# A change to a kernel

A Trainium2 kernel in Tile for eight cores. Each change is traced through the code before it is run; then its result is given, and at the end why.

## The inputs

From the reference program:

~~~python
D_MODEL = 1024
BATCH = 1
SEQ = 128
DEPTH = 2
DEC_BATCH = 1
DEC_SEQ = 512
PAST_LEN = 128
GRID_W = 64
HEAD_DIM = 64
N_HEADS = 8
N_KV_HEADS = 2
GROUP = N_HEADS // N_KV_HEADS
ATTN_W = N_HEADS * HEAD_DIM
KV_W = N_KV_HEADS * HEAD_DIM
WINDOW = 128
BLOCK = 128
HY_W = 512
FILT_EMB = 33
FILT_BANDS = (FILT_EMB - 1) // 2
FILT_HIDDEN = 64
D_FF = 2816
CONV_W = 3
ROPE_BASE = 10000.0
LN_EPS = 1e-5
DEEPNORM_ALPHA = (2 * DEPTH) ** 0.25
DEEPNORM_BETA = (8 * DEPTH) ** -0.25
IN_COLS = ATTN_W + 2 * KV_W + 3 * HY_W + 2 * D_MODEL
SPLITS = [ATTN_W, ATTN_W + KV_W, ATTN_W + 2 * KV_W, ATTN_W + 2 * KV_W + 3 * HY_W,
          ATTN_W + 2 * KV_W + 3 * HY_W + D_MODEL]
kernel_name = 'hybrid_dit_swa_hyena_deepnorm_step'
~~~

The reference program's inputs, by name, type and shape, before any split over the cores:

~~~text
x_prompt: bfloat16 [1, 128, 1024]
x_sample: bfloat16 [1, 512, 1024]
cache_k: bfloat16 [1, 2, 128, 2, 64]
cache_v: bfloat16 [1, 2, 128, 2, 64]
c: bfloat16 [1, 1024]
c_ctx: bfloat16 [1024]
w_ada: bfloat16 [2, 1024, 6144]
b_ada: bfloat16 [2, 6144]
w_in: bfloat16 [2, 1024, 4352]
attn_sink: bfloat16 [2, 8]
hy_conv_w: bfloat16 [2, 3, 1536]
hy_conv_b: bfloat16 [2, 1536]
filt_w1: bfloat16 [2, 33, 64]
filt_b1: bfloat16 [2, 64]
filt_freq1: bfloat16 [2, 64]
filt_w2: bfloat16 [2, 64, 64]
filt_b2: bfloat16 [2, 64]
filt_freq2: bfloat16 [2, 64]
filt_w3: bfloat16 [2, 64, 1024]
hy_bias: bfloat16 [2, 512]
w_pa: bfloat16 [2, 512, 1024]
w_pb: bfloat16 [2, 512, 1024]
w_out: bfloat16 [2, 1024, 1024]
ln1_g: bfloat16 [2, 1024]
ln1_b: bfloat16 [2, 1024]
w_up: bfloat16 [2, 1024, 5632]
ffn_conv_w: bfloat16 [2, 3, 2816]
ffn_conv_b: bfloat16 [2, 2816]
w_down: bfloat16 [2, 2816, 1024]
ln2_g: bfloat16 [2, 1024]
ln2_b: bfloat16 [2, 1024]
~~~

## The kernel

This version passes the check below. Parts that the changes do not touch are left out, as marked.

~~~python
import math
import numpy as np
import concourse.bass as bass
from concourse import mybir
BF = mybir.dt.bfloat16
F32 = mybir.dt.float32
I32 = mybir.dt.int32
AF = mybir.ActivationFunctionType
OP = mybir.AluOpType
AX = mybir.AxisListType
import ml_dtypes
BF_NP = ml_dtypes.bfloat16
# ... lines 13 to 17 left out
def input_shard_spec():
    a = ("core_a", "core_b", "hbm")
    return {
# ... lines 21 to 25 left out
        "hy_bias": (None, a),
        "w_pa": (None, None, a),
        "w_pb": (None, None, a),
# ... lines 29 to 36 stand in the diff
    }
def _tables():
    t = {}
    t["ident"] = np.eye(128).astype(BF_NP)
# ... lines 41 to 70 left out
    C, S = dft(512)
# ... lines 72 to 77 left out
    def feats(L):
# ... lines 79 to 83 left out
    tp, fp = feats(128)
# ... lines 85 to 87 left out
    win = np.zeros((8, 128, 5, 2, 64), np.float32)
# ... lines 89 to 101 left out
def segs(c0, c1):
    out = []
    if c0 < 128:
        out.append((c0, min(c1, 128), 1))
    if c1 > 128:
        out.append((max(c0, 128), c1, 0))
    return out
UCH = [(0, 384), (384, 640)]
DCH = [(0, 383), (383, 640)]
# ... lines 111 to 115 left out
def kernel(tc, ins, outs):
    nc = tc.nc
    tabs = {k: nc.inline_tensor(v, name="tab_" + k) for k, v in _tables().items()}
    pid = nc.partition_id()
    kvh = pid // 4
    mm_ = nc.tensor.matmul
    V = nc.vector
    S = nc.scalar
# ... lines 124 to 126 left out
    with es:
        P1 = es.enter_context(tc.sbuf_pool(name="p1", bufs=1))
        P2 = es.enter_context(tc.sbuf_pool(name="p2", bufs=2))
        PW = es.enter_context(tc.sbuf_pool(name="pw", bufs=1))
        PA = es.enter_context(tc.sbuf_pool(name="pa", bufs=2))
        PS = es.enter_context(tc.psum_pool(name="ps", bufs=1))
        def psum(tag, dt=F32, w=512):
            return PS.tile([128, w], dt, name="ps_" + tag, tag="ps", bufs=8)
        gate_on = [None]
        def dma(out, in_, eng=None):
            i = (eng or nc.sync).dma_start(out=out, in_=in_)
            if gate_on[0] is not None:
                tc.add_manual_dep(i.ins, gate_on[0].ins.name, SYNC, reason="throttle")
            return i
# ... lines 141 to 147 left out
        ident = P1.tile([128, 128], BF, name="ident")
# ... lines 149 to 160 left out
        def load_const(nm, shape, view, dt=BF):
            t = P1.tile(shape, dt, name="c_" + nm)
            dma(t[:], view)
            cst[nm] = t
            return t
# ... lines 166 to 172 left out
        hcw = ins["hy_conv_w"].rearrange("l j c -> j l c")
        hcb = ins["hy_conv_b"]
        sink = P1.tile([128, 2], BF, name="sink")
        hyb = P1.tile([1, 2, 64], BF, name="hyb")
        def vrow(r, n, w0, w1, src):
            t, o = (vb1, 0) if r < 8 else (vb2, 8)
            dma(t[2 * (r - o):2 * (r - o) + 2 * n, w0:w1], src, nc.gpsimd)
        def vectors_a():
            vrow(0, 3, 0, 64, hcw[:, :, bass.ds(pid * 64 + 512, 64)])
            vrow(0, 3, 64, 128, hcw[:, :, bass.ds(pid * 64, 64)])
            vrow(3, 1, 0, 64, hcb[:, bass.ds(pid * 64 + 512, 64)])
            vrow(3, 1, 64, 128, hcb[:, bass.ds(pid * 64, 64)])
            vrow(4, 3, 0, 64, hcw[:, :, bass.ds(pid * 64 + 1024, 64)])
            vrow(7, 1, 0, 64, hcb[:, bass.ds(pid * 64 + 1024, 64)])
            dma(sink[:], ins["attn_sink"].rearrange("l o -> o l").to_broadcast([128, 2]), nc.gpsimd)
            dma(hyb[:], ins["hy_bias"][:, :].unsqueeze(0), nc.gpsimd)
        def vectors_b():
# ... lines 190 to 197 stand in the diff
                vrow(17 + i, 1, 0, w, ins["ffn_conv_b"][:, i * 128:i * 128 + w])
        fw = []
        for l in range(2):
            w1b = P1.tile([33, 64], BF, name=f"w1b{l}")
# ... lines 202 to 210 stand in the diff
        win_src = [0] * 2
        def load_win_a(l):
            t = PW.tile([128, 8, 640], BF, name="win", tag="win")
            load_win_c(l, t, ((256, pid * 64 + 1792), (320, kvh * 64 + 640)))
            return t
        def load_win_c(l, t, cols):
            src = ins["w_in"][l].rearrange("(k p) n -> p k n", p=128)
            for o, off in cols:
                dma(t[:, :, o:o + 64], src[:, :, bass.ds(off, 64)])
        def load_win_r(l, t):
            load_win_c(l, t, ((128, pid * 64 + 1280), (192, pid * 64 + 768), (0, kvh * 64 + 512), (64, pid * 64)))
        def load_win_b(l, t):
            src = ins["w_in"][l].rearrange("(k p) n -> p k n", p=128)
            dma(t[:, :, 384:512], src[:, :, bass.ds(pid * 128 + 2304, 128)])
            dma(t[:, :, 512:640], src[:, :, bass.ds(pid * 128 + 3328, 128)])
        onesdf = P1.tile([128, 1], F32, name="onesdf")
        V.memset(onesdf[:], 1.0 / 1024)
        dmy = P1.tile([128, 1], F32, name="dmy")
        onesd = P1.tile([128, 1], BF, name="onesd")
        V.memset(onesd[:], 1.0 / 1024)
        tp = psum("sm", BF, 1024)
# ... lines 232 to 238 left out
        V.tensor_tensor(out=cT[:, 2:4, :], in0=cF[:], in1=cT[:, 0:2, :], op=OP.subtract)
        vt = P1.tile([128, 72], F32, name="vt")
        vta = P1.tile([128, 12], F32, name="vta")
        tp = psum("sm", BF, 1024)
# ... lines 243 to 245 left out
        def vec_filt():
            tp = psum("sm", BF, 1024)
            nc.tensor.transpose(tp[:, 0:8], vbf[:], ident[0:8, 0:8])
            V.tensor_copy(vtf[:], tp[:, 0:8])
        def vec_a():
            tp = psum("sm", BF, 1024)
# ... lines 252 to 255 left out
        def vec_b():
            tp = psum("sm", BF, 1024)
# ... lines 258 to 260 left out
        def vcol(r, l, p0=0, p1=128):
            return vt[p0:p1, 2 * r + l:2 * r + l + 1]
        modv = [P1.tile([128, 6, 2], F32, name=f"modv{l}") for l in range(2)]
        def ada_chunk(l, s):
# ... lines 265 to 268 left out
            add, mul = (1.0, None) if s in (1, 4) else (0.0, 0.5 if s == 2 else None)
# ... lines 270 to 289 left out
        def corr(l, which_ln, W, nc_):
            h = nc_ // 2
            cp = P1.tile([4, nc_], BF, name=f"crp{l}{which_ln}", tag="crp")
            cs = P1.tile([4, nc_], BF, name=f"crs{l}{which_ln}", tag="crs")
            E = eab[l, which_ln]
            for q in range(2):
                ps = psum("at")
                for k in range(8):
                    mm_(ps[0:40, :h], E[:, k, :], W[:, k, q * h:(q + 1) * h], start=k == 0, stop=k == 7)
                S.copy(cp[:, q * h:(q + 1) * h], ps[0:4, :h])
                V.tensor_copy(cs[:, q * h:(q + 1) * h], ps[32:36, :h])
            crt[l, which_ln] = (cs, cp)
        def corr_mm(ps, p, key, o, c0, c1):
            sg = segs(c0, c1)
            for i, (s0, s1, w) in enumerate(sg):
                mm_(ps[0:p, s0 - c0:s1 - c0], crt[key][w][:, o:o + p], lnr["rw"][c0][:, s0 - c0:s1 - c0], start=False, stop=True, skip_group_check=True)
        agb = P1.tile([128, 8], F32, name="agb")
        sinkf = P1.tile([128, 2], F32, name="sinkf")
        sinkp = P1.tile([128, 2], F32, name="sinkp")
        ax = P2.tile([128, 640], F32, name="ax", tag="ax")
        xp = psum("mm", BF, 1024)
        for i in range(5):
            nc.tensor.transpose(xp[:, i * 128:(i + 1) * 128], xt[:, i, :], ident[:])
# ... lines 313 to 322 stand in the diff
        hmod = S.mul(ax[:], xp[:, 0:640], ALPHA)
        def pair(nm, ch):
            return [P1.tile([128, 8, c1 - c0], BF, name=f"{nm}{i}") for i, (c0, c1) in enumerate(ch)]
        e1 = [pair("e1a", [(0, 384), (383, 640)]), pair("e1b", DCH)]
        e2, e3, e4 = pair("e2", UCH), pair("e3", UCH), pair("e4", UCH)
        e5 = pair("e5", DCH)
        est = [[P1.tile([128, 8, 10], F32, name=f"est{a}{b}") for b in range(2)] for a in range(2)]
# ... lines 330 to 332 left out
        def gather(dst, src, pattern="R p f -> S p R f", mode="repeat"):
            cc, sems = cc_box
            s = sems.pop(0)
            inc = cc.remote_dma_broadcast_einops(dst, src, remote_sem=s, **{mode: pattern})
            cc.wait_inc(s, inc, acquire=[dst])
# ... lines 338 to 342 left out
                nc.gpsimd.memset(z[:, p:p + 1], 0.0)
        vectors_a()
        GG = [None, None]
# ... lines 346 to 381 stand in the diff
            psA = psum("mm")
            psB = psum("mm")
            w3v = fw[l][2][:].rearrange("k d c -> k (d c)")
            for q in range(5):
                h, c = divmod(q * 128, 384)
                o = psB[:, c:c + 128] if h else psA[:, c:c + 128]
                mm_(o, h2[h * 64:(h + 1) * 64, c:c + 128], w3v[h * 64:(h + 1) * 64], start=True, stop=True)
            wv = cst["win"]
            V.tensor_tensor(out=hw[:, 0:3, :], in0=psA[:, 0:384].rearrange("p (a b) -> p a b", a=3), in1=wv[:, 0:3, :], op=OP.mult)
            V.tensor_tensor(out=hw[:, 3:5, :], in0=psB[:, 0:256].rearrange("p (a b) -> p a b", a=2), in1=wv[:, 3:5, :], op=OP.mult)
            for i in (0, 1):
                V.tensor_tensor(out=hw[0:1, i, 0:64], in0=hw[0:1, i, 0:64], in1=hyb[:, l, :], op=OP.add)
            hsd = P1.tile([128, 2, 5, 64], BF, name="fhsd", tag="fhsd")
            V.tensor_tensor(out=hsd[:, 0], in0=hw[:, :, 0:64], in1=hw[:, :, 64:128], op=OP.add)
            V.tensor_tensor(out=hsd[:, 1], in0=hw[:, :, 64:128], in1=hw[:, :, 0:64], op=OP.subtract)
            fst[l] = hsd
        def filt_dft(l):
            hsd = fst[l]
            ps = psum("mm")
            D = cst["dft"]
            for cs in range(2):
                for j in range(4):
                    o = cs * 256 + j * 64
                    for i in range(4):
                        mm_(ps[:, o:o + 64], D[:, cs, i, j * 128:(j + 1) * 128], hsd[:, cs, 1 + i, :], start=i == 0, stop=i == 3)
            g = P1.tile([128, 768], F32, name=f"GG{l}", tag="GG")
            S.copy(g[:, 0:512], ps[:])
            V.tensor_copy(g[:, 512:768], ps[:, 0:256])
            GG[l] = g
            ps = psum("mm")
            Dp = cst["dftp"]
            for cs in range(2):
                mm_(ps[:, cs * 64:cs * 64 + 64], Dp[:, cs, :], hsd[:, cs, 0, :], start=True, stop=True)
            g = P1.tile([128, 192], F32, name=f"GGp{l}", tag="GGp")
            V.tensor_copy(g[:, 0:128], ps[:, 0:128])
            V.tensor_copy(g[:, 128:192], ps[:, 0:64])
            GGp[l] = g
# ... lines 419 to 431 left out
        def load_pab(l):
            t = PW.tile([128, 8, 128], BF, name="wpab", tag="wpab")
            dma(t[0:64], ins["w_pa"][l].rearrange("(k p) n -> p k n", p=64))
            dma(t[64:128], ins["w_pb"][l].rearrange("(k p) n -> p k n", p=64))
            t2 = PW.tile([128, 8, 128], BF, name="wout", tag="wout")
            dma(t2[:], ins["w_out"][l].rearrange("(k p) n -> p k n", p=128))
            return t, t2
        def load_up(l):
            t = PW.tile([128, 8, 704], BF, name="wup", tag="wup")
            src = ins["w_up"][l].rearrange("(k p) n -> p k n", p=128)
            dma(t[:, :, 0:352], src[:, :, bass.ds(pid * 352, 352)])
            dma(t[:, :, 352:704], src[:, :, bass.ds(pid * 352 + 2816, 352)])
            return t
        def load_dn(l):
            t2 = PW.tile([128, 3, 1024], BF, name="wdn", tag="wdn")
# ... lines 447 to 469 stand in the diff
            w = P2.tile([128, 7, 5], F32, name="lw", tag="lw")
# ... lines 471 to 477 stand in the diff
            V.tensor_scalar(out=wi[:, 0:m], in0=ve.bitcast(I32), scalar1=1, scalar2=None, op0=OP.logical_shift_right)
            V.tensor_scalar(out=y0.bitcast(I32), in0=wi[:, 0:m], scalar1=-1.0, scalar2=float(0x5F3759DF), op0=OP.mult, op1=OP.add)
            V.tensor_tensor(out=q, in0=y0, in1=y0, op=OP.mult)
            V.tensor_scalar(out=ys, in0=y0, scalar1=0.375, scalar2=None, op0=OP.mult)
# ... lines 482 to 487 stand in the diff
            return sc
        def ln_rows(sc, ranges):
            c0 = ranges[0][0]
            tl = [t for r in ranges for t in lntiles(*r)]
            n = ranges[-1][1] - c0
            pt = psum("at", BF, 1024)
            for i, t in enumerate(tl):
                nc.tensor.transpose(pt[0:4, i * 128:(i + 1) * 128], sc[:, i, :], ident[:])
            rw = P2.tile([4, 640], BF, name="rw", tag="rw")
            m = len(tl)
            f = m if tl[-1] - c0 == (m - 1) * 128 else m - 1
            V.tensor_copy(rw[:, :f * 128], pt[0:4, :f * 128])
            if f < m:
                V.tensor_copy(rw[:, f * 128:n], pt[0:4, m * 128 - (n - f * 128):m * 128])
            return rw, c0, ranges
        def ln_rows2(t):
            rw, c0, ranges = t
            for r0, r1 in ranges:
                pr = psum("at")
                mm_(pr[:, :r1 - r0], cst["sel"][:, 0, :], rw[:, r0 - c0:r1 - c0], start=True, stop=True)
                S.copy(rbc[:, r0:r1], pr[:, :r1 - r0])
                lnr["rw"][r0] = rw[:, r0 - c0:r1 - c0]
        def ln_apply(yf, c0, c1, eng=None):
            n = c1 - c0
            pm = psum("at")
            mm_(pm[:, :n], cst["sel"][:, 1, :], lnr["rw"][c0], start=True, stop=True)
            t1 = P2.tile([128, 384], F32, name="t1", tag="t1", bufs=3)
            V.tensor_tensor(out=t1[:, :n], in0=yf[:, c0:c1], in1=pm[:, :n], op=OP.subtract)
            (eng or V).tensor_tensor(out=t1[:, :n], in0=t1[:, :n], in1=rbc[:, c0:c1], op=OP.mult)
            return t1
# ... lines 518 to 526 left out
        def ip_mm(l, ci, j, B):
            c0, c1 = DCH[ci]
            n = c1 - c0
            src = e1[l][ci]
            W = win_t[l]
            ps = psum("mm")
            for k in range(8):
                i = mm_(ps[:, :n], W[:, k, j * 128:(j + 1) * 128], src[:, k, 0:n], start=k == 0, stop=k == 7)
                marks.setdefault(("in", l), i)
                if j == 3:
                    marks.setdefault(("gate", l), i)
            ipp[ci, j] = ps
        def ip_ev(l, ci, j, B):
# ... lines 540 to 586 left out
        def ip(l, ci, j, B):
            ip_mm(l, ci, j, B)
            ip_ev(l, ci, j, B)
# ... lines 590 to 618 left out
            V.scalar_tensor_tensor(out=B["uv"][0:64, c0:c1], in0=p2[0:64, :n], scalar=vcol(7, l, 0, 64), in1=B["xx"][0:64, c0:c1],
                                   op0=OP.add, op1=OP.mult)
        def uv_trans(l, B, b0, b1):
            tp = psum("at", BF, 1024)
            m = b1 - b0
            for i in range(m):
                nc.tensor.transpose(tp[:, i * 128:(i + 1) * 128], B["uv"][:, (b0 + i) * 128:(b0 + i + 1) * 128], ident[:])
# ... lines 626 to 638 left out
        def hy_prod(l, B, sample):
# ... lines 640 to 647 left out
            yf = P1.tile([128, 2, wd], BF, name="yf", tag=f"yf{nf}")
# ... lines 649 to 651 left out
        def hy_idft_mm(l, B, sample):
            nf = 4 if sample else 1
            n = 512 if sample else 128
            yf = hst[sample]
# ... lines 656 to 666 left out
        def att_scores(l, B, bs):
            ckT, cv = layer_w[l]["ctx"]
            st = []
# ... lines 670 to 735 left out
        def kv_prep(l, B):
            tp = psum("sm", BF, 1024)
            nc.tensor.transpose(tp[:, 0:64], B["kq"][0:64, 0:128], ident[0:64, 0:64])
            kvt = P2.tile([128, 128], BF, name="kvt", tag="kvt")
            V.tensor_copy(kvt[:, 0:64], tp[:, 0:64])
            V.tensor_copy(kvt[:, 64:128], B["uvT"][:, 0, 64:128])
            B["kvt"] = kvt
        def kv_out(l, B):
            gather(ekv[:], B["kvt"][:])
            for r in (0, 4):
                nc.sync.dma_start(out=outs[2][0, l, :, r // 4, :], in_=ekv[:, r, 0:64])
                nc.sync.dma_start(out=outs[3][0, l, :, r // 4, :], in_=ekv[:, r, 64:128])
        def proj(l, B, ci):
            c0, c1 = UCH[ci]
            n = c1 - c0
            wpab, wout = layer_w[l]["pab"]
            pa = psum("mm")
            pb = psum("mm")
# ... lines 754 to 759 stand in the diff
            V.scalar_tensor_tensor(out=tb[:, :n], in0=B["g"][:, 1, c0:c1], scalar=1.0, in1=pb[:, :n], op0=OP.add, op1=OP.mult)
            V.tensor_tensor(out=B["mg"][:, c0:c1], in0=ta[:, :n], in1=tb[:, :n], op=OP.add)
            gather(e3[ci][:], B["mg"][:, c0:c1])
        def out_mm(l, B, ci):
            c0, c1 = UCH[ci]
            n = c1 - c0
            wpab, wout = layer_w[l]["pab"]
            po = psum("mm")
            for r in range(8):
                mm_(po[:, :n], wout[:, r, :], e3[ci][:, r, :], start=r == 0, stop=r == 7)
# ... lines 770 to 785 stand in the diff
            n = c1 - c0
            wup, wdn = layer_w[l]["up"], layer_w[l].get("dn")
            p = 128 if i < 2 else 96
            for w in which:
                ps = psum("mm")
                for k in range(8):
                    x = mm_(ps[0:p, :n], wup[:, k, w * 352 + i * 128:w * 352 + i * 128 + p], e4[ci][:, k, :], start=k == 0, stop=k == 7)
# ... lines 793 to 795 left out
        def up_e1(l, B, ci, i):
            c0, c1 = UCH[ci]
            d0, d1 = DCH[ci]
# ... lines 799 to 809 left out
        def up_e2(l, B, ci, i):
# ... lines 811 to 814 left out
            for s0, s1, w in segs(d0, d1):
                a = zc(s0)
                m = s1 - s0
                for r in range(3):
                    mm_(pc[0:p, s0 - d0:s1 - d0], t[0:p, 3 * i + r, 0:p], zg[i][0:p, a + r - 1:a + r - 1 + m], start=r == 0, stop=r == 2)
            ge = P2.tile([128, 384], BF, name="ge", tag="ge")
            S.activation(ge[0:p, :d1 - d0], pc[0:p, :d1 - d0], AF.Gelu, bias=vcol(17 + i, l, 0, p))
            cvs[ci, i] = ge
        def up_e3(l, B, ci, i):
            d0, d1 = DCH[ci]
            p = 128 if i < 2 else 96
            V.tensor_tensor(out=B["u2"][0:p, i, d0:d1], in0=cvs[ci, i][0:p, :d1 - d0], in1=B["val"][i][0:p, d0:d1], op=OP.mult)
        def down(l, B, ci, ds=range(8)):
            c0, c1 = DCH[ci]
            n = c1 - c0
            wup, wdn = layer_w[l]["up"], layer_w[l].get("dn")
            for d in ds:
                ps = psum("at")
# ... lines 833 to 839 stand in the diff
            if ds[-1] == 7:
                gather(e5[ci][:], B["pt"][:, :, c0:c1], "R p S f -> S p R f", "rearrange")
        def post_mm(l, B, ci):
            c0, c1 = DCH[ci]
            n = c1 - c0
            ps = psum("mm")
            for r in range(8):
                mm_(ps[:, :n], ident[:], e5[ci][:, r, :], start=r == 0, stop=r == 7)
            for s0, s1, w in segs(c0, c1):
                V.scalar_tensor_tensor(out=B["ax2"][:, s0:s1], in0=ps[:, s0 - c0:s1 - c0], scalar=modv[l][:, 5, w:w + 1],
                                       in1=B["ax2"][:, s0:s1], op0=OP.mult, op1=OP.add)
# ... lines 851 to 882 stand in the diff
            B["q"] = P1.tile([64, 640], BF, name="q", tag="q")
            B["k"] = P1.tile([64, 640], BF, name="k", tag="k")
            B["uv"] = P1.tile([128, 640], BF, name="uv", tag="uv")
            B["uvT"] = P1.tile([128, 5, 128], BF, name="uvT", tag="uvT")
            B["xx"] = P1.tile([128, 640], BF, name="xx", tag="xx")
# ... lines 888 to 890 left out
            B["fo"] = P1.tile([128, 640], BF, name="fo", tag="kq")
            B["h2"] = P2.tile([128, 640], BF, name="h2", tag="h")
            B["hn"] = P2.tile([128, 640], BF, name="hn", tag="h")
# ... lines 894 to 899 stand in the diff
                B["axn"] = P2.tile([128, 640], F32, name="axn", tag="ax")
            return B
        def warm(n):
            ps = psum("at")
# ... lines 904 to 910 stand in the diff
                    ip_mm(l, a[0], a[1], B)
                    gate.append(a)
                    break
            def g_ev():
                while gate:
                    a = gate.pop(0)
                    ip_ev(l, a[0], a[1], B)
# ... lines 918 to 921 left out
            hy_prod(l, B, False)
            dp = att_norm(sp, mp)
# ... lines 924 to 959 stand in the diff
            run("e")
# ... lines 961 to 967 stand in the diff
            sc = ln_chain(5, est[0][0])
            table(AF.Gelu)
            up_mm(l, B, 0, 0)
            run("c")
            rw = ln_rows(sc, UCH)
            up_mm(l, B, 0, 1, (0,))
            ln_rows2(rw)
            run("k")
# ... lines 976 to 986 left out
            run("m")
# ... lines 988 to 991 left out
            up_e2(l, B, 1, 0)
            up_e1(l, B, 1, 1)
# ... lines 994 to 999 stand in the diff
            up_e1(l, B, 1, 2)
            up_e3(l, B, 1, 1)
            up_e2(l, B, 1, 2)
# ... lines 1003 to 1012 stand in the diff
            cc_box[0] = cc
            cc_box[1] = list(cc.sems)
# ... lines 1015 to 1020 stand in the diff
            load_const("cos", [128, 512], tabs["cos"][:, :])
            load_const("sin", [128, 512], tabs["sin"][:, :])
            load_const("dft", [128, 2, 4, 512], tabs["dft"][:, :, :, :])
            ctx0 = load_ctx(0)
            load_const("dftp", [128, 4, 128], tabs["dftp"][:, :, :])
            load_const("mask", [128, 256], tabs["mask"][:, :])
            load_ada(0, 3)
            load_ada(0, 4)
            load_const("idft", [128, 2, 4, 512], tabs["idft"][:, :, :, :])
            load_win_b(0, win_t[0])
# ... lines 1031 to 1048 stand in the diff
            filt_w3(0)
            table(AF.Exp)
            ip_mm(0, 0, 0, B0)
            ip_mm(0, 1, 0, B0)
            uv_trans(0, B0, 0, 5)
            layer_w[0] = {"ctx": ctx_fin(0, ctx0), "pab": pab0, "up": up0}
            ip_ev(0, 0, 0, B0)
            ip_ev(0, 1, 0, B0)
            sp0 = att_scores(0, B0, [-1])
            filt_dft(0)
            def f0c():
                vec_b()
                ada_chunk(0, 3)
                ada_chunk(0, 4)
                affine(0, 1, 0, 4, 3)
# ... lines 1064 to 1074 stand in the diff
                load_ada(0, 5)
                load_ada(1, 1)
                layer_w[0]["dn"] = load_dn(0)
                load_ada(1, 0)
                win_t[1] = load_win_a(1)
                load_win_r(1, win_t[1])
                load_win_b(1, win_t[1])
                box.append(load_ctx(1))
# ... lines 1083 to 1110 stand in the diff
            ip_ev(1, 0, 0, B1)
            layer_w[1] = {"ctx": ctx_fin(1, ctx1)}
            loads_after(marks["chain"])
# ... lines 1114 to 1121 left out
            ip(1, 0, 3, B1)
            def f1e():
                ada_chunk(1, 2)
                ada_chunk(1, 5)
        with tc.collective(replica_groups=ALL, sems=24,
                           shared_outs=[t[:] for t in e1[0] + e2 + e3 + e4 + e5 + [ekv]] + [t[:] for a in est for t in a]) as cc:
# ... lines 1128 to 1135 stand in the diff
            ip_mm(1, 1, 0, B1)
            ln_rows2(rw)
            ip_ev(1, 1, 2, B1)
            ip_ev(1, 1, 1, B1)
            uv_trans(1, B1, 0, 2)
            sp1 = att_scores(1, B1, [-1])
            conv(1, B1, 382, 640)
            ip_ev(1, 1, 0, B1)
# ... lines 1144 to 1157 stand in the diff
~~~

## The check

Each version is built for the chip and then run in the instruction-level simulator with its race detector on. The run must end, and the outputs must be finite and agree with the reference within bounds. A version can fail by a data race, a semaphore race, a deadlock, NaN or inf, wrong values, a read of memory that it has not written, or a refusal by the build. The simulator fills memory that was never written with NaN and refuses most reads of bytes that still belong to an earlier tile. Tile gives a tile its slot at its first write; tiles of one tag take their slots in the order in which the code first writes them, while other ready work may be reordered; a deadlock over slots is found when the kernel is built.

## Change 1, to the kernel above

~~~diff
--- before.py
+++ after.py
@@ -29,8 +29,6 @@
         "w_out": (None, None, a),
         "ln1_g": (None, a),
         "ln1_b": (None, a),
-        "ln2_g": (None, a),
-        "ln2_b": (None, a),
         "ffn_conv_w": (None, None, a),
         "ffn_conv_b": (None, a),
         "w_down": (None, a, None),
@@ -190,8 +188,8 @@
             fcw = ins["ffn_conv_w"].rearrange("l j c -> j l c")
             vrow(20, 1, 0, 128, ins["ln1_g"][:, :])
             vrow(21, 1, 0, 128, ins["ln1_b"][:, :])
-            vrow(22, 1, 0, 128, ins["ln2_g"][:, :])
-            vrow(23, 1, 0, 128, ins["ln2_b"][:, :])
+            vrow(22, 1, 0, 128, ins["ln2_g"][:, bass.ds(pid * 128, 128)])
+            vrow(23, 1, 0, 128, ins["ln2_b"][:, bass.ds(pid * 128, 128)])
             for i in range(3):
                 w = 128 if i < 2 else 96
                 vrow(8 + 3 * i, 3, 0, w, fcw[:, :, i * 128:i * 128 + w])
@@ -202,9 +200,10 @@
             w2b = P1.tile([128, 64], BF, name=f"w2b{l}")
             w3 = P1.tile([128, 2, 64], BF, name=f"w3{l}")
             fw.append((w1b, w2b, w3))
+        def load_f1(l):
+            dma(fw[l][0][:], ins["filt_w1"][l])
         def load_filt(l):
             w1b, w2b, w3 = fw[l]
-            dma(w1b[:], ins["filt_w1"][l])
             for h in (0, 64):
                 dma(w2b[h:h + 64], ins["filt_w2"][l])
                 dma(w3[h:h + 64], ins["filt_w3"][l].rearrange("k (d c) -> k d c", d=2)[:, :, bass.ds(pid * 64, 64)])
@@ -313,10 +312,11 @@
         ada_chunk(0, 1)
         ada_chunk(0, 0)
         h_sb = P2.tile([128, 640], BF, name="h", tag="h")
+        load_const("feats", [33, 768], tabs["feats"][:, :], F32)
+        load_f1(0)
+        load_f1(1)
         win_t = [load_win_a(0), None]
-        load_win_c(0, win_t[0], ((128, pid * 64 + 1280), (192, pid * 64 + 768)))
-        load_const("feats", [33, 768], tabs["feats"][:, :], F32)
-        load_filt(0)
+        load_win_c(0, win_t[0], ((128, pid * 64 + 1280),))
         for c0, c1, w in segs(0, 383) + segs(383, 640):
             V.tensor_scalar(out=h_sb[:, c0:c1], in0=xp[:, c0:c1], scalar1=modv[0][:, 1, w:w + 1],
                             scalar2=modv[0][:, 0, w:w + 1], op0=OP.mult, op1=OP.add)
@@ -346,36 +346,42 @@
         GGp = [None, None]
         fst = {}
         def filt_prep(l):
-            w1b, w2b, w3 = fw[l]
-            w1f = P1.tile([33, 64], F32, name=f"w1f{l}", tag="w1f")
-            V.tensor_copy(w1f[:], w1b[:])
-            w2f = P1.tile([128, 64], F32, name=f"w2f{l}", tag="w2f")
-            V.tensor_copy(w2f[:], w2b[:])
-            fq = P1.tile([128, 4], F32, name=f"fq{l}", tag="fq")
+            w1f = P1.tile([33, 64], F32, name=f"w1f{l}")
+            V.tensor_copy(w1f[:], fw[l][0][:])
+            fq = P1.tile([128, 4], F32, name=f"fq{l}")
             for a in range(2):
                 V.tensor_scalar(out=fq[:, 2 * a:2 * a + 1], in0=vtf[:, 2 + 4 * a + l:3 + 4 * a + l], scalar1=1.0 / (2 * math.pi),
                                 scalar2=None, op0=OP.mult)
                 V.tensor_tensor(out=fq[:, 2 * a + 1:2 * a + 2], in0=fq[:, 2 * a:2 * a + 1], in1=vtf[:, 4 * a + l:4 * a + l + 1],
                                 op=OP.mult)
-            fst[l] = (w1f, w2f, fq)
+            fst[l] = [w1f, None, fq, fh0t[:, l, :], None]
+        def filt_prep2(l):
+            w2f = P1.tile([128, 64], F32, name=f"w2f{l}")
+            V.tensor_copy(w2f[:], fw[l][1][:])
+            fst[l][1] = w2f
+        fh0t = P1.tile([128, 2, 384], F32, name="fh0", tag="u2")
         def filt_mlp(l, a):
-            w1f, w2f, fq = fst[l][0:3]
+            w1f, w2f, fq, h0, _ = fst[l]
             M = 1.5 * 2.0 ** 23
             ps = psum("mm")
             for h in range(2):
                 if a == 0:
                     mm_(ps[h * 64:(h + 1) * 64, 0:384], w1f[:], cst["feats"][:, h * 384:(h + 1) * 384], start=True, stop=True)
                 else:
-                    mm_(ps[h * 64:(h + 1) * 64, 0:384], w2f[h * 64:(h + 1) * 64, :], fst[l][3][h * 64:(h + 1) * 64, :], start=True, stop=True)
+                    mm_(ps[h * 64:(h + 1) * 64, 0:384], w2f[h * 64:(h + 1) * 64, :], h0[h * 64:(h + 1) * 64, :], start=True, stop=True)
             u = P2.tile([128, 384], F32, name="fu", tag="t1", bufs=3)
             V.tensor_scalar(out=u[:, :384], in0=ps[:, :384], scalar1=fq[:, 2 * a:2 * a + 1],
                             scalar2=fq[:, 2 * a + 1:2 * a + 2], op0=OP.mult, op1=OP.add)
             rn = P2.tile([128, 512], F32, name="frn", tag="t2", bufs=1)
             V.tensor_scalar(out=rn[:, :384], in0=u[:, :384], scalar1=M, scalar2=None, op0=OP.add)
             V.scalar_tensor_tensor(out=u[:, :384], in0=rn[:, :384], scalar=-M, in1=u[:, :384], op0=OP.add, op1=OP.subtract)
-            h = P1.tile([128, 384], F32 if a == 0 else BF, name=f"fh{a}", tag="u2" if a == 0 else "fh1")
-            S.activation(h[:], u[:, :384], AF.Sin, scale=-2 * math.pi)
-            fst[l] = fst[l] + (h,)
+            if a == 0:
+                h = h0
+            else:
+                ht = P1.tile([128, 384], BF, name="fh1", tag="fh1") if l == 0 else P2.tile([128, 384], BF, name="fh1", tag="sq")
+                h = ht[:]
+                fst[l][4] = ht
+            S.activation(h, u[:, :384], AF.Sin, scale=-2 * math.pi)
         def filt_w3(l):
             h2 = fst[l][4]
             hw = P1.tile([128, 5, 128], F32, name="fhw", tag="pt")
@@ -447,23 +453,27 @@
             dma(t2[:, 0:2, :], ins["w_down"][l][0:256].rearrange("(k p) n -> p k n", p=128))
             dma(t2[0:96, 2, :], ins["w_down"][l][256:352])
             return t2
-        def ln_sq(yf, c0, c1):
+        def ln_sq(yf, c0, c1, yb, dve):
             sq = P2.tile([128, 384], BF, name="sq", tag="sq")
             S.activation(sq[:, :c1 - c0], yf[:, c0:c1], AF.Square)
+            if dve:
+                V.tensor_copy(yb[:, c0:c1], yf[:, c0:c1])
+            else:
+                S.copy(yb[:, c0:c1], yf[:, c0:c1])
             return sq
         def ln_stats(yf, parts, eslot):
             ps = psum("at")
             tl = [(t, sq, c0) for sq, c0, c1 in parts for t in lntiles(c0, c1)]
             m = len(tl)
             for i, (t, sq, c0) in enumerate(tl):
-                mm_(ps[:, i:i + 1], yf[:, t:t + 128], onesdf[:], start=True, stop=True)
+                mm_(ps[:, i:i + 1], yf[:, t:t + 128], onesd[:], start=True, stop=True)
             for i, (t, sq, c0) in enumerate(tl):
                 mm_(ps[:, m + i:m + i + 1], sq[:, t - c0:t - c0 + 128], onesd[:], start=True, stop=True)
             st = P2.tile([128, 10], F32, name="st", tag="st")
             S.copy(st[:, 0:2 * m], ps[:, 0:2 * m])
             gather(eslot[:, :, 0:2 * m], st[:, 0:2 * m])
         lnr = {"rw": {}}
-        def ln_chain(m, eslot):
+        def ln_chain(m, eslot, rows=True):
             sm = P2.tile([128, 10], F32, name="lsm", tag="lsm")
             marks["chain"] = V.tensor_reduce(out=sm[:, 0:2 * m], in_=eslot[:, :, 0:2 * m].rearrange("p r f -> p f r"), axis=AX.X, op=OP.add)
             mu = sm[:, 0:m]
@@ -471,7 +481,8 @@
             sqm, ve, w1, y0, r, q, ys = (w[:, a, 0:m] for a in range(7))
             sc = P2.tile([128, 5, 4], BF, name="lsc", tag="lsc")
             V.scalar_tensor_tensor(out=sqm, in0=mu, scalar=-1.0, in1=mu, op0=OP.mult, op1=OP.mult)
-            V.tensor_copy(sc[:, 0:m, 0], mu)
+            if rows:
+                V.tensor_copy(sc[:, 0:m, 0], mu)
             V.tensor_tensor(out=ve, in0=sqm, in1=sm[:, m:2 * m], op=OP.add)
             V.tensor_scalar(out=ve, in0=ve, scalar1=0.0, scalar2=EPS, op0=OP.max, op1=OP.add)
             wi = P2.tile([128, 5], I32, name="lwi", tag="lwi")
@@ -482,6 +493,9 @@
             V.tensor_tensor(out=w1, in0=q, in1=ve, op=OP.mult)
             V.scalar_tensor_tensor(out=q, in0=w1, scalar=-10.0 / 3.0, in1=w1, op0=OP.add, op1=OP.mult)
             V.scalar_tensor_tensor(out=r, in0=q, scalar=5.0, in1=ys, op0=OP.add, op1=OP.mult)
+            if not rows:
+                V.scalar_tensor_tensor(out=w[:, 5, 0:m], in0=mu, scalar=-1.0, in1=r, op0=OP.mult, op1=OP.mult)
+                return w
             V.tensor_copy(sc[:, 0:m, 2], r)
             V.tensor_tensor(out=sc[:, 0:m, 1], in0=ve, in1=r, op=OP.mult)
             V.tensor_tensor(out=sc[:, 0:m, 3], in0=r, in1=sc[:, 0:m, 2], op=OP.subtract)
@@ -754,6 +768,10 @@
             for r in range(8):
                 marks["proj", l, ci] = mm_(pa[:, :n], wpab[0:64, r, :], e2[ci][0:64, r, :], start=r == 0, stop=r == 7)
                 mm_(pb[:, :n], wpab[64:128, r, :], e2[ci][64:128, r, :], start=r == 0, stop=r == 7)
+            return pa, pb
+        def proj_ev(l, B, ci, pa, pb):
+            c0, c1 = UCH[ci]
+            n = c1 - c0
             ta = P2.tile([128, 384], F32, name="ma", tag="t1", bufs=3)
             tb = P2.tile([128, 512], F32, name="mb", tag="t2", bufs=1)
             V.scalar_tensor_tensor(out=ta[:, :n], in0=B["g"][:, 0, c0:c1], scalar=1.0, in1=pa[:, :n], op0=OP.add, op1=OP.mult)
@@ -770,16 +788,18 @@
             for s0, s1, w in segs(c0, c1):
                 V.scalar_tensor_tensor(out=B["ax"][:, s0:s1], in0=po[:, s0 - c0:s1 - c0], scalar=modv[l][:, 2, w:w + 1],
                                        in1=B["ax"][:, s0:s1], op0=OP.mult, op1=OP.add)
-            return ln_sq(B["ax"], c0, c1), c0, c1
+            return ln_sq(B["ax"], c0, c1, B["yb"], ci == 1), c0, c1
         def out_send(l, B, ci):
             c0, c1 = UCH[ci]
             scale_a(B["ax"], c0, c1, ab[l, 1], B["h2"])
             gather(e4[ci][:], B["h2"][:, c0:c1])
         def out_fin(l, B, ci):
             c0, c1 = UCH[ci]
-            n = c1 - c0
-            t1 = ln_apply(B["ax"], c0, c1, nc.gpsimd)
-            S.activation(B["ax2"][:, c0:c1], t1[:, :n], AF.Identity, scale=agb[:, 0 + l:1 + l], bias=agb[:, 2 + l:3 + l])
+            finq[ci] = ln_apply(B["ax"], c0, c1, nc.gpsimd)
+        def out_fin2(l, B, ci):
+            c0, c1 = UCH[ci]
+            S.activation(B["ax2"][:, c0:c1], finq[ci][:, :c1 - c0], AF.Identity, scale=agb[:, 0 + l:1 + l], bias=agb[:, 2 + l:3 + l])
+        finq = {}
         upp = {}
         def up_mm(l, B, ci, i, which=(0, 1)):
             c0, c1 = UCH[ci]
@@ -833,7 +853,7 @@
                 for i in range(3):
                     p = 128 if i < 2 else 96
                     mm_(ps[:, :n], wdn[0:p, i, d * 128:(d + 1) * 128], B["u2"][0:p, i, c0:c1], start=i == 0, stop=i == 2)
-                if d % 2:
+                if d % 2 and not (ci == 1 and d > 4):
                     V.tensor_copy(B["pt"][:, d, c0:c1], ps[:, :n])
                 else:
                     S.copy(B["pt"][:, d, c0:c1], ps[:, :n])
@@ -851,32 +871,64 @@
             if l == 0:
                 scale_a(B["ax2"], c0, c1, ab[l, 2], B["hn"])
                 gather(e1[1][ci][:], B["hn"][:, c0:c1])
-            postq[ci] = ln_sq(B["ax2"], c0, c1), c0, c1
+            postq[ci] = ln_sq(B["ax2"], c0, c1, B["yb2"], True), c0, c1
         postq = {}
         def post_st(l, B, ci):
-            ln_stats(B["ax2"], [postq[ci]], est[1][ci])
-        def post_fin(l, B, ci, last):
+            ln_stats(B["yb2"], [postq[ci]], est[1][ci])
+        def post_fin(l, B, ci):
             c0, c1 = DCH[ci]
             n = c1 - c0
             t1 = ln_apply(B["ax2"], c0, c1)
-            if not last:
-                S.activation(B["axn"][:, c0:c1], t1[:, :n], AF.Identity, scale=agb[:, 4 + l:5 + l], bias=agb[:, 6 + l:7 + l])
-            else:
-                o = B["fo"]
-                V.tensor_scalar(out=o[:, c0:c1], in0=t1[:, :n], scalar1=vcol(22, l), scalar2=vcol(23, l), op0=OP.mult, op1=OP.add)
-                i0 = (c0 + 127) // 128 if ci == 0 else DCH[0][1] // 128
-                i1 = c1 // 128
-                m = i1 - i0
-                tp = psum("mm", BF, 1024)
-                for i in range(m):
-                    nc.tensor.transpose(tp[:, i * 128:(i + 1) * 128], o[:, (i0 + i) * 128:(i0 + i + 1) * 128], ident[:])
-                ot = P2.tile([128, 4, 128], BF, name="ot", tag="ot", bufs=1)
-                V.tensor_copy(ot[:, 0:m, :], tp[:, :m * 128].rearrange("p (a b) -> p a b", b=128))
-                eo = e1[0][1 - ci][:].rearrange("p a b -> p (a b)")[:, 0:m * 1024].rearrange("p (i r d) -> p i r d", r=8, d=128)
-                gather(eo, ot[:, 0:m, :], "R p i d -> S p i R d")
-                for q in range(i0, i1):
-                    dst = outs[0][0] if q == 0 else outs[1][0, (q - 1) * 128:q * 128, :]
-                    nc.sync.dma_start(out=dst, in_=eo[:, q - i0].rearrange("p r d -> p (r d)"))
+            S.activation(B["axn"][:, c0:c1], t1[:, :n], AF.Identity, scale=agb[:, 4 + l:5 + l], bias=agb[:, 6 + l:7 + l])
+        FT = [(0, 1), (2, 3, 4)]
+        fin = {}
+        def fin_load():
+            t = PW.tile([128, 5, 1024], BF, name="fin", tag="win")
+            dma(t[:, 0, :], ins["ln2_g"][1:2, :].to_broadcast([128, 1024]))
+            dma(t[:, 1, :], ins["ln2_b"][1:2, :].to_broadcast([128, 1024]))
+            fin["t"] = t
+            fin["yb"] = P1.tile([128, 640], BF, name="fyb", tag="uv")
+            fin["sq"] = P1.tile([128, 640], BF, name="fsq", tag="xx")
+            fin["eo"] = [e1[0][1 - ci][:].rearrange("p a b -> p (a b)")[:, 0:len(FT[ci]) * 1024].rearrange("p (i r d) -> p i r d", r=8, d=128)
+                         for ci in range(2)]
+        def fin_mm(B, ci):
+            c0, c1 = DCH[ci]
+            n = c1 - c0
+            ps = psum("mm")
+            for r in range(8):
+                mm_(ps[:, :n], ident[:], e5[ci][:, r, :], start=r == 0, stop=r == 7)
+            for s0, s1, w in segs(c0, c1):
+                V.scalar_tensor_tensor(out=fin["yb"][:, s0:s1], in0=ps[:, s0 - c0:s1 - c0], scalar=modv[1][:, 5, w:w + 1],
+                                       in1=B["ax2"][:, s0:s1], op0=OP.mult, op1=OP.add)
+            S.activation(fin["sq"][:, c0:c1], fin["yb"][:, c0:c1], AF.Square)
+            m = len(FT[ci])
+            tp = psum("mm", BF, 1024)
+            for i, q in enumerate(FT[ci]):
+                nc.tensor.transpose(tp[:, i * 128:(i + 1) * 128], fin["yb"][:, q * 128:(q + 1) * 128], ident[:])
+            ot = P2.tile([128, 4, 128], BF, name="ot", tag="ot", bufs=1)
+            V.tensor_copy(ot[:, 0:m, :], tp[:, :m * 128].rearrange("p (a b) -> p a b", b=128))
+            fin["ot"] = ot
+        def fin_send(ci):
+            gather(fin["eo"][ci], fin["ot"][:, 0:len(FT[ci]), :], "R p i d -> S p i R d")
+        def fin_stats(ci):
+            m = len(FT[ci])
+            ps = psum("at")
+            for i, q in enumerate(FT[ci]):
+                mm_(ps[:, i:i + 1], fin["yb"][:, q * 128:(q + 1) * 128], onesd[:], start=True, stop=True)
+                mm_(ps[:, m + i:m + i + 1], fin["sq"][:, q * 128:(q + 1) * 128], onesd[:], start=True, stop=True)
+            st = P2.tile([128, 10], F32, name="st", tag="st")
+            S.copy(st[:, 0:2 * m], ps[:, 0:2 * m])
+            gather(est[1][ci][:, :, 0:2 * m], st[:, 0:2 * m])
+        def fin_apply(ci, sc):
+            t = fin["t"]
+            for i, q in enumerate(FT[ci]):
+                o = t[:, 2 + (q % 3), :]
+                y = fin["eo"][ci][:, i].rearrange("p r d -> p (r d)")
+                S.activation(o, y, AF.Identity, scale=sc[:, 4, i:i + 1], bias=sc[:, 5, i:i + 1])
+                V.tensor_tensor(out=o, in0=o, in1=t[:, 0, :], op=OP.mult)
+                V.tensor_tensor(out=o, in0=o, in1=t[:, 1, :], op=OP.add)
+                dst = outs[0][0] if q == 0 else outs[1][0, (q - 1) * 128:q * 128, :]
+                nc.sync.dma_start(out=dst, in_=o)
         def bufs_for(l, ax_t):
             B = {}
             B["kq"] = P1.tile([128, 640], BF, name="kq", tag="kq")
@@ -894,6 +946,8 @@
             B["u2"] = P1.tile([128, 3, 640], BF, name="u2", tag="u2")
             B["val"] = [P1.tile([128, 640], BF, name=f"val{i}", tag=f"val{i}") for i in range(3)]
             B["pt"] = P1.tile([128, 8, 640], BF, name="pt", tag="pt")
+            B["yb"] = P1.tile([128, 640], BF, name="yb", tag="uv")
+            B["yb2"] = P1.tile([128, 640], BF, name="yb2", tag="xx")
             B["ax"] = ax_t
             B["ax2"] = P2.tile([128, 640], F32, name="ax2", tag="ax")
             if l == 0:
@@ -904,7 +958,7 @@
             for i in range(n):
                 mm_(ps[:], ident[:], cst["dft"][:, 0, 0, :], start=True, stop=True)
         def front3(l, B, h, sp):
-            gi = iter([(0, 3), (0, 4)] if l == 0 else [])
+            gi = iter([(0, 3), (0, 4), (1, 3)] if l == 0 else [(1, 3), (1, 4)])
             gate = []
             def g_mm():
                 for a in gi:
@@ -924,36 +978,40 @@
             hy_prod(l, B, True)
             s23 = att_scores(l, B, [2, 3])
             pp = att_pt(sp, dp)
-            g_mm()
+            if l == 0:
+                g_mm()
             m01 = att_soft(l, s01)
             att_po(l, B, sp, pp)
             hy_idft_mm(l, B, False)
             hy_idft_mm(l, B, True)
             m23 = att_soft(l, s23)
             g_ev()
+            g_mm()
             d01 = att_norm(s01, m01)
             p01 = att_pt(s01, d01)
             hy_out(l, B, False)
             hy_out(l, B, True)
-            g_mm()
             att_po(l, B, s01, p01)
             gather(e2[0][:], B["ah"][:, 0:384])
             d23 = att_norm(s23, m23)
             p23 = att_pt(s23, d23)
-            ip_mm(l, 1, 3, B)
+            g_ev()
+            g_mm()
             att_po(l, B, s23, p23)
             gather(e2[1][:], B["ah"][:, 384:640])
             g_ev()
-            ip_ev(l, 1, 3, B)
             if "c" in h:
                 h["c"]()
-            ip(l, 1, 4, B)
             ffn_diags(l)
         def back(l, B, h):
             run = lambda k: h[k]() if k in h else None
             run("o")
-            proj(l, B, 0)
-            proj(l, B, 1)
+            pj = proj(l, B, 0)
+            if l == 0:
+                ip(l, 1, 4, B)
+            proj_ev(l, B, 0, *pj)
+            pj = proj(l, B, 1)
+            proj_ev(l, B, 1, *pj)
             run("p")
             kv_prep(l, B)
             corr(l, 1, layer_w[l]["up"], 704)
@@ -961,7 +1019,7 @@
             q0 = out_mm(l, B, 0)
             out_send(l, B, 0)
             q1 = out_mm(l, B, 1)
-            ln_stats(B["ax"], [q0, q1], est[0][0])
+            ln_stats(B["yb"], [q0, q1], est[0][0])
             out_send(l, B, 1)
             run("a")
             warm(4)
@@ -994,6 +1052,8 @@
             out_fin(l, B, 0)
             out_fin(l, B, 1)
             down(l, B, 0)
+            out_fin2(l, B, 0)
+            out_fin2(l, B, 1)
             up_e3(l, B, 1, 0)
             up_mm(l, B, 1, 2)
             up_e2(l, B, 1, 1)
@@ -1003,10 +1063,18 @@
             up_e3(l, B, 1, 2)
             table(AF.Exp)
             kv_out(l, B)
-            post_mm(l, B, 0)
+            run("n")
+            if l == 0:
+                post_mm(l, B, 0)
+            else:
+                fin_mm(B, 0)
+                fin_send(0)
             run("d")
             down(l, B, 1, range(4))
-            post_st(l, B, 0)
+            if l == 0:
+                post_st(l, B, 0)
+            else:
+                fin_stats(0)
             down(l, B, 1, range(4, 8))
         with tc.collective(replica_groups=ALL, sems=24,
                            shared_outs=[t[:] for t in e1[0] + e1[1] + e2 + e3 + e4 + e5 + [ekv]] + [t[:] for a in est for t in a] + [t[:] for t in eab.values()]) as cc:
@@ -1015,6 +1083,9 @@
             for ci, (c0, c1) in enumerate(DCH):
                 gather(e1[0][ci][:, :, 0:c1 - c0], h_sb[:, c0:c1])
             loads_after(hmod)
+            load_win_c(0, win_t[0], ((192, pid * 64 + 768),))
+            load_filt(0)
+            load_filt(1)
             load_win_c(0, win_t[0], ((0, kvh * 64 + 512), (64, pid * 64)))
             load_const("win", [128, 5, 128], tabs["win"][bass.ds(pid * 128, 128), :].rearrange("p (a b) -> p a b", b=128), F32)
             load_const("rot", [128, 128], tabs["rot"][:, :])
@@ -1031,18 +1102,22 @@
             load_const("sel", [4, 2, 128], tabs["sel"][:, :, :])
             pab0 = load_pab(0)
             up0 = load_up(0)
-            load_filt(1)
             vec_filt()
+            filt_prep(0)
+            filt_prep(1)
+            filt_mlp(0, 0)
+            filt_mlp(1, 0)
             vec_a()
-            filt_prep(0)
             B0 = bufs_for(0, ax)
             conv_diags(0)
             vectors_b()
+            filt_prep2(0)
+            filt_prep2(1)
             ip(0, 0, 2, B0)
-            filt_mlp(0, 0)
             ip(0, 0, 1, B0)
+            filt_mlp(0, 1)
             ip(0, 1, 2, B0)
-            filt_mlp(0, 1)
+            filt_mlp(1, 1)
             ip(0, 1, 1, B0)
             conv(0, B0, 0, 382)
             conv(0, B0, 382, 640)
@@ -1064,11 +1139,10 @@
             def f0p():
                 loads_after(marks["proj", 0, 0])
                 load_ada(0, 2)
-                filt_mlp(1, 0)
+                filt_w3(1)
             def f0e():
+                filt_dft(1)
                 ada_chunk(0, 2)
-            def f0b():
-                filt_mlp(1, 1)
             front3(0, B0, {"c": f0c}, sp0)
             def f0k():
                 loads_after(marks["up", 0])
@@ -1083,28 +1157,26 @@
                 load_ada(1, 3)
                 load_ada(1, 4)
             def f0a():
-                filt_w3(1)
                 ada_chunk(0, 5)
             def f0m():
                 ada_chunk(1, 1)
                 ada_chunk(1, 0)
                 affine(0, 2, 1, 1, 0)
             def f0l():
-                filt_dft(1)
                 conv_diags(1)
             box = []
-            back(0, B0, {"o": lambda: filt_prep(1), "p": f0p, "e": f0e, "k": f0a, "m": f0m, "a": f0b, "c": f0k, "d": f0l})
+            back(0, B0, {"p": f0p, "e": f0e, "k": f0a, "m": f0m, "c": f0k, "d": f0l, "n": lambda: corr(0, 2, win_t[1], 640)})
             ctx1 = box[0]
             B1 = bufs_for(1, B0["axn"])
             sc = ln_chain(3, est[1][0])
-            corr(0, 2, win_t[1], 640)
+            ip_mm(1, 0, 2, B1)
             post_mm(0, B0, 1)
             rw = ln_rows(sc, DCH[0:1])
-            ip_mm(1, 0, 2, B1)
+            ip_mm(1, 0, 1, B1)
             post_st(0, B0, 1)
             ln_rows2(rw)
             ip_ev(1, 0, 2, B1)
-            ip(1, 0, 1, B1)
+            ip_ev(1, 0, 1, B1)
             scB = ln_chain(3, est[1][1])
             ip_mm(1, 0, 0, B1)
             conv(1, B1, 0, 382)
@@ -1128,8 +1200,8 @@
             cc_box[0] = cc
             cc_box[1] = list(cc.sems)
             def g1a():
-                post_fin(0, B0, 0, False)
-                post_fin(0, B0, 1, False)
+                post_fin(0, B0, 0)
+                post_fin(0, B0, 1)
             ip_mm(1, 1, 2, B1)
             ip_mm(1, 1, 1, B1)
             rw = ln_rows(scB, DCH[1:2])
@@ -1144,14 +1216,12 @@
             ip(1, 0, 4, B1)
             uv_trans(1, B1, 2, 5)
             front3(1, B1, {}, sp1)
-            back(1, B1, {"e": f1e, "p": g1a})
-            sc = ln_chain(3, est[1][0])
-            post_mm(1, B1, 1)
-            rw = ln_rows(sc, DCH[0:1])
-            ln_rows2(rw)
-            post_st(1, B1, 1)
-            post_fin(1, B1, 0, True)
-            sc = ln_chain(3, est[1][1])
-            rw = ln_rows(sc, DCH[1:2])
-            ln_rows2(rw)
-            post_fin(1, B1, 1, True)
+            back(1, B1, {"e": f1e, "p": g1a, "c": fin_load})
+            scA = ln_chain(2, est[1][0], rows=False)
+            warm(6)
+            fin_mm(B1, 1)
+            fin_stats(1)
+            fin_send(1)
+            fin_apply(0, scA)
+            scB = ln_chain(3, est[1][1], rows=False)
+            fin_apply(1, scB)
~~~

### Trace

1. Hunks in order.
   - `ln2_g` and `ln2_b` leave the shard list; rows 22 and 23 are sliced by `pid * 128`.
   - `load_f1` splits off `load_filt`; the window loads and `feats` are reordered.
   - `filt_prep`, `filt_prep2` and `filt_mlp` are rebuilt around `fh0t` (tag `u2`), with layer 1's second hidden tile on P2 tag `sq`.
   - `ln_sq` also writes a bf16 copy; `ln_stats` multiplies by `onesd`; `ln_chain` gains `rows=False`.
   - `proj` splits off `proj_ev`; `out_fin` splits off `out_fin2`.
   - `down` moves one evacuation (d=7 for ci=1, and d=5) to ScalarE.
   - The last layer gets `fin_load`, `fin_mm`, `fin_send`, `fin_stats` and `fin_apply`, on tags `win`, `uv`, `xx`, `ot`.
   - `front3`, `back` and the main sequence are reordered.

2. Shards. Each core now holds the full `ln2_g`, so `bass.ds(pid * 128, 128)` picks the slice that the old spec delivered. `fin_load` reads row 1, all 1024 columns, broadcast to 128 partitions. Its bf16 destination matches the HWDGE loads of other inputs into bf16 tiles, so the same input dtype implies no cast. `vcol(22, l)` has no printed reader left, but the rows keep the per-core meaning.

3. Filter, first half. Does anything read before its write? `load_f1(0)` and `load_f1(1)` and `feats` precede the collective; `vec_filt()` writes `vtf`, then `filt_prep` builds `w1f` and `fq`. `filt_prep` sets slot 3 to `fh0t[:, l, :]`; `fh0t` is assigned before any call. `filt_mlp(l, 0)` writes 384 fp32 columns for each l. `filt_prep2` copies `w2b`, loaded by `load_filt(0)` and `load_filt(1)` after `hmod`, before `filt_mlp(0, 1)`. Each read has its writer.

4. Filter slots. `fh0t` takes 2·384·4 = 3072 bytes against `u2`'s 3·640·2 = 3840, and its last read is `filt_mlp(1, 1)`, long before `B["u2"]` is written in `up_e3`. Layer 1's `ht` holds one of two `sq` slots until `filt_w3(1)` in hook `p`; the first printed `ln_sq` comes in `out_mm`, after `p`. `fhw` uses tag `pt` at `p`, before `down` writes `B["pt"]`. `fhsd` of layer 0 is last read in `filt_dft(0)`, before `front3`. `GG` of layer 1 is written at `e`, after layer 0's `hy_prod`. The untagged `w1f{l}`, `w2f{l}` and `fq{l}` grow SBUF by roughly half a KiB; the total cannot be formed.

5. Do `w1f0` and `w1f1` share a slot by default tag? The older `w1b{l}` tiles were both live: `load_filt(1)` preceded `filt_prep(0)`'s read of `w1b0`. The names differ by layer, so most likely they separate them.

6. Gate matmuls. For l=0, `gi` yields (0,3), (0,4), (1,3), one per `g_mm`, each followed by `g_ev`. Then `ip(l, 1, 4, B)` runs in `back` before `proj_ev(…0…)`. That order matters: `UCH[0]` ends at 384 while `DCH[0]` ends at 383, so column 383 of gate 1 comes from chunk 1. It is written first. For l=1 the early `g_mm` is skipped, and (1,3) and (1,4) are finished inside `front3`. PSUM: `pa`, `pb` and one ip tile are three of eight slots. In `front3` a gate tile is now held over `att_pt` and `hy_out`; the attention bodies are left out, but layer 0's old order already held a gate tile across both `hy_idft_mm` calls and `att_soft`.

7. Norm copies. `B["yb"]` (tag `uv`, 1280 bytes, equal) is written at `out_mm`, after the convolution and transposes of `B["uv"]`. `B["yb2"]` (tag `xx`) is written in `post_mm(0, B0, 0)` and `post_mm(0, B0, 1)` and last read in `post_st(0, B0, 1)`, which precedes `ip_ev(1, 0, 2, B1)`; B1's `xx` comes later. For l=1 `yb2` is never written and takes no slot. `ln_stats` now has bf16 on both operands, with fp32 PSUM accumulation.

8. `out_fin` keeps two `t1` tiles of three over `down(l, B, 0)`, which allocates none; `out_fin2` frees them. `ax2` is complete (0:384, 384:640) before `post_mm` or `fin_mm` reads it. GpSimd's operands `t1` and `rbc` are SBUF; the Trainium skill bars GpSimd from PSUM only, and `pm` stays with VectorE.

9. `corr(0, 2, win_t[1], 640)` moved to hook `n`. `affine(0, 2, 1, 1, 0)` in `m` and `load_win_*(1)` in `c` come earlier. The `crp` and `crs` slots pass from layer 0's (0,1) key, whose printed uses belong to up work traced before `n`. The load of `win_t[1]` follows layer 0's last window read, the `ip` after `proj`. No cycle appears.

10. `fin_load`: 5·1024·2 = 10240 bytes, equal to `win`'s 8·640·2. It runs at `c` of layer 1, after every `ip_mm(1, …)`. Views `eo`: ci=0 needs 2048 of `e1[0][1]`'s 8·257 = 2056; ci=1 needs 3072 of 8·384 = 3072. Both fit.

11. `fin_mm(B1, 0)` writes columns 0:383 and transposes blocks 0 and 1 (0:256). `fin_mm(B1, 1)` writes 383:640 and transposes 256:640, whose 256:383 part chunk 0 wrote. `sq` covers the same ranges. `fin_stats(0)` fills 4 columns and `ln_chain(2, …)` reads 4; the second uses 6 and 6. `ot` has one buffer: the second write follows `fin_send(0)`, which Tile's tracking orders.

12. `ln_chain(rows=False)` returns `w`: index 4 is r, index 5 is overwritten with −mu·r after q's last read. `fin_apply` computes r·y − mu·r, then gamma and beta. fp32 per-partition scale and bias suit ScalarE. `lw` has two slots for `scA` and `scB`. Output rows use slots 2,3 for q=0,1, then 4,2,3; the reuse waits on the tracked DMAs.

13. Could a fast core overwrite a peer's `e1[0]` or `est[1]`? Their layer 0 reads lie upstream of layer 1 gathers that every core has waited on. Printed gathers in the second collective: two e2, two e3, two e4, one est[0], two e5, one ekv, two sends, two stats, which is 14 against 24; hidden helpers cannot be counted, but the change replaces gathers one for one.

14. No printed line leads to a failure. The riskiest access is the sharing of `uv` and `xx` by the bf16 copies, closed by `post_st(0, B0, 1)` preceding `ip_ev(1, 0, 2, B1)`. Remaining doubt lies in hidden PSUM lifetimes and the SBUF total. The forecast is a pass.

Verdict before the run: it passes the check (chance of passing: 82 in 100).

### Result

The version passed the check.

## Why change 1 passed

A near version read memory that it had not written, or went out of bounds:

~~~text
concourse.bass_interp.WorkerFailure: Worker process crashed during simulation: 2 (exit code 1), 3 (exit code 1), 4 (exit code 1), 5 (exit code 1), 6 (exit code 1), 7 (exit code 1), 8 (exit code 1)
Worker 2 raised RuntimeError: Attempt to read data for sbuf tensor g_366 (id: 99) accessed memory that's partially uninitialized
(The other workers' errors are in this exception's `raised`, and on stderr.)
~~~

From that version to this one:

~~~diff
--- before.py
+++ after.py
@@ -769,4 +769,8 @@
                 marks["proj", l, ci] = mm_(pa[:, :n], wpab[0:64, r, :], e2[ci][0:64, r, :], start=r == 0, stop=r == 7)
                 mm_(pb[:, :n], wpab[64:128, r, :], e2[ci][64:128, r, :], start=r == 0, stop=r == 7)
+            return pa, pb
+        def proj_ev(l, B, ci, pa, pb):
+            c0, c1 = UCH[ci]
+            n = c1 - c0
             ta = P2.tile([128, 384], F32, name="ma", tag="t1", bufs=3)
             tb = P2.tile([128, 512], F32, name="mb", tag="t2", bufs=1)
@@ -1003,8 +1007,10 @@
             run = lambda k: h[k]() if k in h else None
             run("o")
-            proj(l, B, 0)
+            pj = proj(l, B, 0)
             if l == 0:
                 ip(l, 1, 4, B)
-            proj(l, B, 1)
+            proj_ev(l, B, 0, *pj)
+            pj = proj(l, B, 1)
+            proj_ev(l, B, 1, *pj)
             run("p")
             kv_prep(l, B)
~~~

It holds because `proj_ev` for chunk 0 runs only after the second gate has been written through column 383. `UCH[0]` is `(0, 384)` and `DCH[0]` is `(0, 383)`, so `in0=B["g"][:, 1, c0:c1]` reads 384 columns while the window matmuls of chunk 0 supply 383. Column 383 comes from chunk 1, that is from `ip(l, 1, 4, B)`. Change 1 took that call out of the end of `front3`, where the earlier kernel ran it before `proj(l, B, 0)`. In layer 0 it now stands between `pj = proj(l, B, 0)` and `proj_ev(l, B, 0, *pj)`.

The near version kept the evacuation inside `proj`, so layer 0 read the gate before that `ip`. Its message names `g_366` as "partially uninitialized", which fits one missing column of gate 1. The column itself is likely rather than named, since the body of `ip_ev` is left out. The rule comes from the message and the check: an SBUF read by VectorE, as here, must cover only written bytes.

Layer 1 needs no such call, because `gi` there is `[(1, 3), (1, 4)]` and `front3` runs both. On a chip the near version would probably have multiplied by leftover bytes with no report (not run).

The trace in hindsight. Step 6 decided it: it set column 383 against the two chunk tables and found `ip(l, 1, 4, B)` ahead of `proj_ev`. Step 14 nevertheless named the `uv` and `xx` sharing as riskiest. Step 1 is false in "moves one evacuation": `not (ci == 1 and d > 4)` moves two, d=5 and d=7. Step 9 is false in "printed uses": no call of `corr_mm` is printed, so the release of the `crp` and `crs` slots rested on left-out lines. Step 13's 14 gathers recount correctly, but only over printed lines. The pass, which includes the build, settles the open doubts over hidden PSUM lifetimes and the SBUF total; it is not a run on the chip.

To carry over. When a matmul that fills the last column of a consumer's chunk is moved, compare the producer's and consumer's chunk tables (383 against 384 here) and place the consumer's first read after the chunk that writes the overlap column, for each layer.
